# A change to a kernel

A Trainium2 kernel in raw Bass. Each change is traced through the code before it is run; then its result is given, and at the end why.

## The inputs

From the reference program:

~~~python
D_MODEL = 1024
BATCH = 1
SEQ = 512
DEPTH = 2
CTX_LEN = 256
GRID_W = 64
HA = 8
DH_A = 64
DV_A = 2 * DH_A
D_A = HA * DV_A
ROPE_BASE = 10000.0
Q_BLOCK = 128
F_GROUPS = 4
F_GROUP_W = 128
D_F = F_GROUPS * F_GROUP_W
HC = 8
HS_C = 64
D_C = HC * HS_C
LORA_W = 64
LORA_A = 64
LORA_G = 128
D_CS = 2 * D_C + 2 * LORA_W + 2 * LORA_A
D_CO = D_C + LORA_G
N_BRANCH = 3
D_FF = 2816
CONV_W = 3
LN_EPS = 1e-5
GN_EPS = HS_C * 1e-5
HEAD_NORM_EPS = 1e-5
IN_GROUPS = (('q', HA * 2 * DH_A), ('k', HA * 2 * DH_A), ('v', D_A), ('f', D_F),
             ('cs', D_CS), ('co', D_CO), ('gate', N_BRANCH * D_MODEL))
D_IN = 2 * HA * 2 * DH_A + D_A + D_F + D_CS + D_CO + N_BRANCH * D_MODEL
kernel_name = 'hybrid_diffattn_fnet_rwkv7_prefix_block'
_drawn_inputs = setup_inputs
def setup_inputs(seed: int = 0) -> dict:
    key = jax.random.key(seed)
    ks = iter(jax.random.split(key, 40))
    f32 = jnp.float32
    L, D = DEPTH, D_MODEL
    beta = (8.0 * DEPTH) ** -0.25
    def nrm(shape, scale):
        return scale * jax.random.normal(next(ks), shape, f32)
    def unif(shape, lo, hi):
        return jax.random.uniform(next(ks), shape, f32, lo, hi)
    return {
        'x': nrm((BATCH, SEQ, D), 1.0),
        'c': nrm((BATCH, D), 1.0),
        'ctx': nrm((BATCH, CTX_LEN, D), 1.0),
        'c_ctx': nrm((D,), 1.0),
        'ada_w': nrm((L, D, 6 * D), 0.5 * D ** -0.5),
        'ada_b': nrm((L, 6 * D), 0.01),
        'w_in': nrm((L, D, D_IN), D ** -0.5),
        'lam_qk': nrm((L, 4, DH_A), 0.1),
        'subln_g': 1.0 + nrm((L, DV_A), 0.02),
        'tshift_mu': unif((L, 2, D_CS + D_CO), 0.0, 0.5),
        'rw_w0': unif((L, 2, D_C), -5.0, 0.0),
        'rw_w2': nrm((L, 2, LORA_W, D_C), 0.5 * LORA_W ** -0.5),
        'rw_a0': nrm((L, 2, D_C), 0.5),
        'rw_a2': nrm((L, 2, LORA_A, D_C), 0.5 * LORA_A ** -0.5),
        'rw_g2': nrm((L, LORA_G, D_C), LORA_G ** -0.5),
        'rw_kk': 1.0 + nrm((L, D_C), 0.1),
        'rw_ka': 1.0 + nrm((L, D_C), 0.1),
        'rw_rk': nrm((L, HC, HS_C), 0.1),
        'rw_lnw': 1.0 + nrm((L, D_C), 0.02),
        'rw_lnb': nrm((L, D_C), 0.02),
        'w_pa': nrm((L, D_A, D), D_A ** -0.5),
        'w_pf': nrm((L, D_F, D), D_F ** -0.5),
        'w_pc': nrm((L, D_C, D), D_C ** -0.5),
        'w_o': nrm((L, D, D), beta * D ** -0.5),
        'ln1_g': 1.0 + nrm((L, D), 0.02),
        'ln1_b': nrm((L, D), 0.02),
        'ffn_up': nrm((L, D, 2 * D_FF), D ** -0.5),
        'ffn_conv': nrm((L, CONV_W, D_FF), CONV_W ** -0.5),
        'ffn_conv_b': nrm((L, D_FF), 0.02),
        'ffn_down': nrm((L, D_FF, D), beta * D_FF ** -0.5),
        'ln2_g': 1.0 + nrm((L, D), 0.02),
        'ln2_b': nrm((L, D), 0.02),
    }
def setup_inputs(seed=0):
    import zlib
    import numpy as np
    out = dict(_drawn_inputs(seed))
    spreads = {}
    factors = {'ctx': 3.386,
     'ada_b': 8.0,
     'lam_qk': 8.0,
     'subln_g': 43.045,
     'rw_w2': 8.0,
     'rw_a0': 6.398,
     'rw_a2': 7.756,
     'rw_kk': 8.0,
     'rw_ka': 6.442,
     'rw_rk': 3.454,
     'rw_lnw': 64.0,
     'rw_lnb': 52.939,
     'ffn_conv_b': 21.412}
    for name, (base, spread) in spreads.items():
        noise = np.random.default_rng([zlib.crc32(name.encode()), seed]).standard_normal(out[name].shape)
        drawn = base * np.exp(spread * noise) if base else spread * noise
        out[name] = __import__('jax').numpy.asarray(drawn.astype(out[name].dtype))
    for name, factor in factors.items():
        out[name] = (out[name] * factor).astype(out[name].dtype)
    return out
~~~

## The kernel

This version passes the check below. Parts that the changes do not touch are left out, as marked.

~~~python
import math
from contextlib import ExitStack, contextmanager
import numpy as np
import concourse.bass as bass
from concourse import mybir
F32 = mybir.dt.float32
I32 = mybir.dt.int32
F32R = mybir.dt.float32r
ALU = mybir.AluOpType
ACT = mybir.ActivationFunctionType
AX = mybir.AxisListType
P = 128
D_MODEL, SEQ, CTX_LEN, DEPTH, GRID_W = 1024, 512, 256, 2, 64
TOK = SEQ + CTX_LEN
KT = D_MODEL // P
LT, CT = SEQ // P, CTX_LEN // P
NT = LT + CT
HA, DH_A, DV = 8, 64, 128
# ... lines 19 to 45 left out
def tables():
# ... lines 47 to 62 left out
    tok = np.arange(SEQ)
# ... lines 64 to 71 left out
    for name, n in (("dft_lat", SEQ), ("dft_ctx", CTX_LEN)):
        k = np.arange(n)
        at = 2 * np.pi * (np.outer(k, k) % n) / n
        s = 1.0 / math.sqrt(n * F_GROUP_W)
        both = np.stack([np.cos(at) * s, -np.sin(at) * s])
# ... lines 77 to 79 left out
def stage(nc, done=None):
    sems = {}
    def sem(name):
        if name not in sems:
            sems[name] = nc.alloc_semaphore(nc.get_next_instruction_name() + "_" + name)
        return sems[name]
    with nc.Block(no_gpsimd_drain=True) as block:
        yield block, sem
    if sems:
        nc.clear_and_free_semaphores(list(sems.values()))
# ... lines 90 to 95 left out
def program(nc, A, out):
    with ExitStack() as top:
        def sb(scope, name, shape, dt=F32):
            return scope.enter_context(nc.sbuf_tensor(nc.get_next_instruction_name() + "_" + name, shape, dt))
        ps = top.enter_context(nc.psum_tensor("ps", [P, 4096], F32))
        bank = lambda b, n=512, o=0: ps[:, b * 512 + o:b * 512 + o + n]
# ... lines 102 to 134 left out
        def ada_copy(act, sem, u, b):
# ... lines 136 to 138 left out
            for j in range(4):
                m = act.activation(ada_row[32 * j:32 * j + 2, :], ps[32 * j:32 * j + 2, b * 512:(b + 1) * 512], ACT.Copy)
# ... lines 141 to 158 left out
        with ExitStack() as sc, stage(nc) as (block, sem):
# ... lines 160 to 183 left out
            def _(sp):
                for dst, at, n, src in row_src:
                    sp.dma_start(dst[at:at + n, :], src).then_inc(sem("rows_in"), 16)
                sp.dma_start(x[:, 0:LT, :], A["x"].rearrange("b (t p) d -> p (b t) d", p=P)).then_inc(sem("x_in"), 16)
                sp.dma_start(x[:, LT:NT, :], A["ctx"].rearrange("b (t p) d -> p (b t) d", p=P)).then_inc(sem("x_in"), 16)
# ... lines 189 to 217 left out
            def _(dve):
# ... lines 219 to 231 left out
                for l in range(DEPTH):
# ... lines 233 to 235 left out
                    dve.tensor_tensor(nlam[l][:, :], lexp[:, l, 1:2], lexp[:, l, 0:1], ALU.subtract).then_inc(sem("half"), 1)
                    dve.tensor_tensor(mu_own[l][:, :], a[:, PA["mu0"]:PA["mu0"] + 15], a[:, PA["mu1"]:PA["mu1"] + 15],
                                      ALU.add).then_inc(sem("half"), 1)
                    dve.wait_ge(sem("half"), 2 * l + 2)
# ... lines 240 to 242 left out
        def norm(l, i_shift, i_scale, nt, h):
            lat, ctx = LT, nt - LT
            n_tok = nt * P
            with ExitStack() as sc, stage(nc) as (block, sem):
# ... lines 247 to 285 left out
                def _(act):
                    act.wait_ge(sem("var"), 1)
                    act.activation(rs[:, 0:nt], rs[:, 0:nt], ACT.Sqrt).then_inc(sem("std"), 1)
                    for j in range(KT):
# ... lines 290 to 292 left out
                        for s, (at, n) in enumerate(BOTH if ctx else LAT):
                            m = act.activation(hf[:, j % 3, at:at + n], bank(2 * (j % 4), n, at), ACT.Identity, bias=sh(j, s), scale=sl(j, s))
# ... lines 295 to 310 left out
        def split_hi(act, sem, rings, n, kt=KT):
# ... lines 312 to 315 left out
            act.activation(rings[1][:, n % n_split, 0:kt, :], rings[0][:, n % n_raw, 0:kt, :], ACT.Copy).then_inc(sem("w_hi"), 1)
        def split_lo(eng, sem, rings, n, kt=KT):
# ... lines 318 to 321 left out
        def fm_product(pe, dst, w, a, ks, kt, widths):
            for k in ks:
                for i, (wi, ai) in enumerate(((0, 0), (0, 1), (1, 0))):
                    for at, n in widths:
                        m = pe.matmul(dst[:, at:at + n], w[wi][:, k, :], a[ai][:, k, at:at + n],
# ... lines 327 to 331 left out
        BOTH = ((0, SEQ), (SEQ, CTX_LEN))
        LAT = ((0, SEQ),)
        def rwkv_inputs(l, h, last):
            mains = (R_W, R_A, 0, 1, 2, 3, R_G, 10, 11, 12, 13, 4, 5, 6, 7)
            N = len(mains)
# ... lines 337 to 339 left out
            with ExitStack() as s2, stage(nc) as (block, sem):
# ... lines 341 to 357 left out
                width = lambda t: sum(w for _, w in seqs(t))
# ... lines 359 to 363 left out
                def _(sp):
# ... lines 365 to 373 left out
                    for n in range(N):
# ... lines 375 to 393 left out
                    if ada:
                        ada_load(sp, sem, ring, N, ada[N])
                    store(N - 3)
                    store_lora(6)
                    store(N - 2)
                    store_lora(7)
                    store(N - 1)
# ... lines 401 to 404 left out
                    for i in range(3):
                        sp.wait_ge(sem(f"rv_out{i}"), 16 * len(range(7 + (i - 7) % 3, N, 3)))
# ... lines 407 to 410 left out
                def _(pe):
                    def beside(p):
                        if p in LORA:
                            i = LORA[p]
                            which, t, (at, n) = i // 8, i // 2 % 4, BOTH[i % 2]
# ... lines 416 to 423 left out
                            for d in range(2):
                                r = slice(64 * d, 64 * d + 64)
                                m = pe.matmul(bank(4 + d, n), wl[which][r, t * P:(t + 1) * P], wa[r, which, at:at + n], start=True, stop=True)
                            m.then_inc(sem("lora_mm"), 1)
                        if p in SUMS:
# ... lines 429 to 432 left out
                            for at, n in BOTH:
                                m = pe.matmul(side[0:HC, at:at + n], hd[:, t, :], kk[:, t, at:at + n], start=t == 0, stop=t == CTILES - 1)
                            if t == CTILES - 1:
                                m.then_inc(sem("kk_ss"), 1)
                        if p in SPREAD:
# ... lines 438 to 442 left out
                            for at, n in BOTH:
                                m = pe.matmul(side[:, at:at + n], hdT[:, t, :], inv[:, at:at + n], start=True, stop=True)
                            m.then_inc(sem("spread"), 1)
                    for n in range(N):
# ... lines 447 to 457 left out
                    if ada:
                        ada_step(pe, sem, ring, N, 6)
                        ada_flip(pe, sem, 1, 7)
                    beside(2 * N)
                @block.scalar
                def _(act):
                    def beside(p):
                        if p in LORA:
                            i = LORA[p]
                            which, t, (at, n) = i // 8, i // 2 % 4, BOTH[i % 2]
# ... lines 468 to 470 left out
                            for d in range(2):
                                m = act.activation(lo[:, i // 2 % 2, d, at:at + n], bank(4 + d, n), ACT.Sigmoid,
# ... lines 473 to 478 left out
                    for n in range(N):
                        if n + 1 < N:
# ... lines 481 to 486 left out
                        act.activation(raw(n)[:, 0:w], p_of(n)[:, 0:w], ACT.Copy,
# ... lines 488 to 503 left out
                def _(pool):
                    for n in range(N):
                        split_lo(pool, sem, rings, n)
                @block.vector
                def _(dve):
# ... lines 509 to 511 left out
                    for n in range(N):
                        t = mains[n]
                        if n == N - 1:
                            normed(1)
                        dve.wait_ge(sem("own"), n + 1)
                        for i, (at, w) in enumerate(seqs(t)):
                            o, p = raw(n)[:, at:at + w], p_of(n)[:, at:at + w]
                            dve.scalar_tensor_tensor(o[:, 1:w], p[:, 0:w - 1], pa[l][:, PA["mu0"] + t:PA["mu0"] + t + 1],
                                                     o[:, 1:w], ALU.mult, ALU.add).then_inc(sem(f"prev{i}"), 1)
                        for i, (at, w) in enumerate(seqs(t)):
                            o, p = raw(n)[:, at:at + w], p_of(n)[:, at:at + w]
                            dve.wait_ge(sem(f"prev{i}"), n + 1 if i == 0 else sum(len(seqs(mains[j])) > 1 for j in range(n + 1)))
# ... lines 524 to 533 left out
                        if n == N - 2:
# ... lines 535 to 539 left out
        def rwkv_scan(l, s2, h, last):
# ... lines 541 to 563 left out
            at = [(SEQ, SEQ + P), (SEQ + P, SEQ)] + [(g * P, SEQ - P - g * P) for g in range(LT)]
            want = [not last] * CT + [True] * LT
            n_fm = [6 if w else 5 for w in want]
            n_pr = [6 if w else 4 for w in want]
            before = lambda n, g, d: 2 * sum(n[:g]) + d * n[g]
            y_before = lambda g: 2 * sum(want[:g])
# ... lines 570 to 575 left out
            ends = [sum(p <= s for p, _ in pieces) for s in range(len(slots))]
# ... lines 577 to 598 left out
            rows = lambda i: slice(64 * i, 64 * i + 64)
            side = lambda ap, n_lv, odd: ap.rearrange("p (n w b) -> p n w b", w=2, b=LEVELS[n_lv + 1])[:, :, odd, :]
            state_of = lambda g, q: S[(2 * g + q) % 3]
            with stage(nc) as (block, sem):
                @block.sync
                def _(sp):
# ... lines 605 to 607 left out
                    def inputs(g):
                        for d in range(2):
                            r = slice(at[g][d], at[g][d] + P)
                            raw_of = lambda i: raw_d[:, i:i + CTILES, r]
                            if g:
                                sp.wait_ge(sem("fm"), before(n_fm, g - 1, d) + n_fm[g - 1])
                                if want[g - 1]:
                                    sp.wait_ge(sem(f"rk_out{d}"), 16 * sum(want[:g]))
# ... lines 616 to 621 left out
                            if want[g]:
                                if sum(want[:g]) >= 2:
# ... lines 624 to 626 left out
                    def put_rk(g):
                        for d in range(2):
                            sp.wait_ge(sem("rk"), y_before(g) + d + 1)
                            sp.dma_start(rk_d[:, d, :, at[g][d]:at[g][d] + P], g3(rk[d][:, :])).then_inc(sem(f"rk_out{d}"), 16)
                    def put_y(g):
                        for d in range(2):
                            sp.wait_ge(sem("Ysum"), y_before(g) + d + 1)
                            sp.dma_start(y_d[:, d, :, at[g][d]:at[g][d] + P], g3(yo[d][:, :])).then_inc(sem(f"y_out{d}"), 16)
# ... lines 635 to 641 left out
                    for s, (j, _, widths) in enumerate(slots):
                        if s + 3 < len(slots):
                            load(s + 3)
                        w = sum(w for _, w in widths)
# ... lines 646 to 662 left out
                    for d in range(2):
                        sp.wait_ge(sem(f"y_out{d}"), 16 * sum(want))
                        sp.wait_ge(sem(f"rk_out{d}"), 16 * sum(want))
# ... lines 666 to 700 left out
                                pe.wait_ge(sem("S"), 2 * g)
# ... lines 702 to 806 left out
                            pe.wait_ge(sem("S"), 2 * g + q) if g or q else None
# ... lines 808 to 848 left out
                                    pe.wait_ge(sem("S"), 2 * g + 2)
# ... lines 850 to 868 left out
                def _(act):
                    def copy_pieces(g, *points):
                        for p in points:
                            for i, s, (c0, n_c), ks in parts[span[p, g][0]:span[p, g][1]]:
                                if ks[-1] == KT - 1:
# ... lines 874 to 876 left out
                                    act.activation(res[:, s % 2, c0:c0 + n_c], bank(6 + i % 2, n_c), ACT.Copy,
# ... lines 878 to 895 left out
                    for g in range(N_G):
                        for d in range(2):
                            for n_tm, (b, dst) in enumerate(((0, Kttm), (1, Btm), (2, Ktm), (3, Vtm))):
                                act.wait_ge(sem("tmm"), 8 * g + 4 * d + n_tm + 1)
                                act.activation(dst[d][:, :], bank(b), ACT.Copy).then_inc(sem("tm"), 1)
                            copy_pieces(g, f"prod{d}", f"turn{d}")
                        for n_lv in range(5):
                            for d in range(2):
# ... lines 904 to 906 left out
                                act.activation(side(Y[d][:, :], n_lv, d), side(bank(4 + d), n_lv, d), ACT.Copy).then_inc(sem(f"Y{d}"), 1)
# ... lines 908 to 910 left out
                        for d in range(2):
                            act.wait_ge(sem("MVmm"), 2 * g + d + 1)
                            act.activation(MV[d][:, :], bank(d), ACT.Copy).then_inc(sem("MV"), 1)
                        copy_pieces(g, "W1")
                        for d in range(2):
                            act.wait_ge(sem("W2mm"), 2 * g + d + 1)
                            for q in range(2):
                                r = rows(chunk_of(d, q))
                                act.activation(W2s[q][r, :], ps[r, (4 + d) * 512:(5 + d) * 512], ACT.Copy).then_inc(sem("W2"), 1)
# ... lines 920 to 922 left out
                        if want[g]:
                            for d in range(2):
# ... lines 925 to 927 left out
                                act.activation(yo[d][:, :], bank(4 + d), ACT.Copy).then_inc(sem("YR"), 1)
                        copy_pieces(g, "S1", "end")
                @block.vector
                def _(dve):
                    def sums(g, d):
                        n = 2 * g + d
                        rev = slice(None, None, -1) if d else slice(None)
# ... lines 935 to 954 left out
                    def scaled(g, d):
# ... lines 956 to 966 left out
                        if want[g]:
                            dve.wait_ge(sem("exp"), 4 * n + 4)
                            dve.wait_ge(sem(f"r{d}"), 16 * (sum(want[:g]) + 1))
# ... lines 970 to 982 left out
                    for g in range(N_G):
# ... lines 984 to 1030 left out
                        half = lambda b: ps[:, b * 512:(b + 2) * 512].rearrange("p (b c) -> p b c", b=2)[:, :, 0:256]
                        for q in range(2):
                            S_q, S_n = state_of(g, q), state_of(g, q + 1)
                            if q:
                                dve.wait_ge(sem("S"), 2 * g + q)
# ... lines 1036 to 1040 left out
                                    dve.wait_ge(sem("S"), 2 * g)
# ... lines 1042 to 1049 left out
                            dve.tensor_tensor(U[q][:, :].rearrange("p (b c) -> p b c", b=2), half(0),
# ... lines 1051 to 1054 left out
                            dve.tensor_tensor(s_n, s_n, half(2), ALU.add).then_inc(sem("S"), 1)
                            if q == 0 and g + 1 < N_G:
                                scaled(g + 1, 1)
                        if want_y:
                            for d in range(2):
# ... lines 1060 to 1062 left out
                                dve.tensor_tensor(y, y, half(2 * d).rearrange("p i (t c) -> p t i c", t=CTILES), ALU.add).then_inc(sem("Ysum"), 1)
        def rwkv_output(l, oc, last):
            seqs = LAT if last else BOTH
            n_tok = SEQ if last else TOK
            with ExitStack() as sc, stage(nc) as (block, sem):
# ... lines 1068 to 1085 left out
                def _(pool):
                    for t in range(CTILES):
                        pool.wait_ge(sem(f"in{t}"), 48)
                        pool.tensor_tensor(oc[:, t, 0:n_tok], yd[:, 0, t, 0:n_tok], yd[:, 1, t, 0:n_tok], ALU.add).then_inc(sem("y"), 1)
                        r = rkd[:, 0, t, 0:n_tok]
                        pool.tensor_tensor(r, r, rkd[:, 1, t, 0:n_tok], ALU.add).then_inc(sem("rk_sum"), 1)
                        pool.wait_ge(sem("rk_sum"), t + 1)
                        pool.tensor_scalar(r, r, col("rk", t), None, ALU.mult).then_inc(sem("rk"), 1)
                @block.tensor
                def _(pe):
                    pe.wait_ge(sem("g2"), 32)
                    for t in range(CTILES):
                        def by(dst, stat, mov, name):
                            for at, n in seqs:
                                m = pe.matmul(dst[:, at:at + n], stat, mov[:, at:at + n], start=True, stop=True)
                            m.then_inc(sem(name), 1)
                        if t:
                            pe.wait_ge(sem("done"), t)
                        pe.wait_ge(sem("y"), t + 1)
                        by(pr(0), blkones[:, :], oc[:, t, :], "mean")
                        by(pr(1), g2[:, t * P:(t + 1) * P], gd, "gate")
                        pe.wait_ge(sem("rk"), t + 1)
                        by(pr(2), blkones[:, :], rkd[:, 0, t, :], "bonus")
                        pe.wait_ge(sem("sq"), t + 1)
                        by(pr(3), blkones[:, :], sq[:, t % 2, :], "var")
                @block.scalar
                def _(act):
                    for t in range(CTILES):
                        act.wait_ge(sem("yc"), t + 1)
                        act.activation(sq[:, t % 2, 0:n_tok], yc[:, t % 2, 0:n_tok], ACT.Square).then_inc(sem("sq"), 1)
                        act.wait_ge(sem("v"), t + 1)
                        act.activation(sq[:, t % 2, 0:n_tok], sq[:, t % 2, 0:n_tok], ACT.Sqrt).then_inc(sem("std"), 1)
                        act.wait_ge(sem("yn"), t + 1)
                        act.activation(yc[:, t % 2, 0:n_tok], yc[:, t % 2, 0:n_tok], ACT.Identity, bias=col("lnb", t),
                                       scale=col("lnw", t)).then_inc(sem("yl"), 1)
                @block.vector
                def _(dve):
                    steps = [0]
                    def link(ins):
                        steps[0] += 1
                        ins.then_inc(sem("dve"), 1)
                        dve.wait_ge(sem("dve"), steps[0])
                    for t in range(CTILES):
                        c, s, y = yc[:, t % 2, 0:n_tok], sq[:, t % 2, 0:n_tok], oc[:, t, 0:n_tok]
                        dve.wait_ge(sem("mean"), t + 1)
                        dve.scalar_tensor_tensor(c, pr(0), -1.0 / HS_C, y, ALU.mult, ALU.add).then_inc(sem("yc"), 1)
                        dve.wait_ge(sem("bonus"), t + 1)
                        dve.wait_ge(sem("yc"), t + 1)
                        link(dve.tensor_tensor(y, pr(2), vf[:, t, 0:n_tok], ALU.mult))
                        dve.wait_ge(sem("var"), t + 1)
                        dve.tensor_scalar(s, pr(3), 1.0 / HS_C, GN_EPS, ALU.mult, ALU.add).then_inc(sem("v"), 1)
                        dve.wait_ge(sem("std"), t + 1)
                        link(dve.reciprocal(s, s))
                        dve.tensor_tensor(c, c, s, ALU.mult).then_inc(sem("yn"), 1)
                        dve.wait_ge(sem("yl"), t + 1)
                        link(dve.tensor_tensor(y, y, c, ALU.add))
                        dve.wait_ge(sem("gate"), t + 1)
                        dve.tensor_tensor(y, y, pr(1), ALU.mult).then_inc(sem("done"), 1)
        def attention(l, oa, last):
            nq = LT if last else NT
            q_seqs = LAT if last else BOTH
            q_tok = SEQ if last else TOK
            units = [(j, u) for j in range(HA) for u in range(nq)]
            N = len(units)
            score = lambda n, c, w, o=0: ps[:, ((2 * n + c) % 3) * 1024 + o:((2 * n + c) % 3) * 1024 + o + w]
            aT_ps = lambda a, b: ps[:, 3072 + a:3072 + b]
# ... lines 1152 to 1158 stand in the diff
                ss = sb(so, "ss", [P, N])
                with ExitStack() as sc, stage(nc) as (block, sem):
                    rope = sb(sc, "rope", [P, 2, SEQ])
                    qp = sb(sc, "q_plain", [P, 2, TOK])
                    kp = sb(sc, "k_plain", [P, 2, TOK])
                    vp = sb(sc, "v_fm", [P, 2, TOK])
                    qr = sb(sc, "q_rot", [P, 2, SEQ])
                    kr = sb(sc, "k_rot", [P, 2, SEQ])
                    vt = sb(sc, "v_tm", [P, 2, NT, P])
                    shuf = sb(sc, "shuf", [P, 2, SEQ])
                    rcos = sb(sc, "rcos", [P, 2, SEQ])
                    E = sb(sc, "E", [P, 3, 2, TOK])
                    mx = sb(sc, "mx", [P, 3, 2])
                    rec = sb(sc, "rec", [P, 3])
                    ratio = sb(sc, "ratio", [P, 3])
                    at = sb(sc, "a_T", [P, 2, TOK])
                    sq = sb(sc, "o_sq", [P, 2, NT, P])
                    swap = list(range(16, 32)) + list(range(16))
                    @block.sync
                    def _(sp):
                        sp.dma_start(rope[:, :, :], A["rope"]).then_inc(sem("rope"), 16)
                        for j in range(HA):
                            if j >= 2:
                                sp.wait_ge(sem("s1_mm"), (j - 1) * nq)
                                sp.wait_ge(sem("v_mm"), j - 1)
                                sp.wait_ge(sem("rot"), 2 * (j - 1))
                            sp.dma_start(qp[:, j % 2, 0:q_tok], proj_d[J_Q + j, :, 0:q_tok]).then_inc(sem(f"q_in{j % 2}"), 16)
                            sp.dma_start(kp[:, j % 2, :], proj_d[J_K + j]).then_inc(sem(f"k_in{j % 2}"), 16)
# ... lines 1187 to 1255 stand in the diff
                            act.wait_ge(sem("v_mm"), j + 1)
                            act.activation(vt[:, j % 2, :, :].rearrange("p t d -> p (t d)"), aT_ps(0, TOK), ACT.Copy).then_inc(sem("vt"), 1)
# ... lines 1258 to 1284 stand in the diff
                    def _(pool):
                        def rotate(j):
                            for i in range(2):
                                n = 2 * j + i
                                pool.wait_ge(sem(f"{'qk'[i]}_in{j % 2}"), 16 * (j // 2 + 1))
                                if n >= 2:
                                    pool.wait_ge(sem("rot"), n - 1)
                                pool.tensor_tensor(rcos[:, i, :], (qp, kp)[i][:, j % 2, 0:SEQ], rope[:, 0, :], ALU.mult).then_inc(sem("rcos"), 1)
                                pool.wait_ge(sem("rcos"), n + 1)
                                pool.wait_ge(sem("shuf"), n + 1)
                                pool.tensor_tensor(shuf[:, i, :], shuf[:, i, :], rope[:, 1, :], ALU.mult).then_inc(sem("rsin"), 1)
                                pool.wait_ge(sem("rsin"), n + 1)
                                if j >= 2:
                                    pool.wait_ge(sem("s1_mm"), (j - 1) * nq)
                                pool.tensor_tensor((qr, kr)[i][:, j % 2, :], shuf[:, i, :], rcos[:, i, :], ALU.add).then_inc(sem("rot"), 1)
                        pool.wait_ge(sem("rope"), 16)
                        rotate(0)
                        for j in range(HA):
                            if j + 1 < HA:
                                rotate(j + 1)
                            if j >= 2:
                                pool.wait_ge(sem("ss"), j - 1)
                            for u in range(nq):
                                pool.wait_ge(sem("o_read"), j * nq + u + 1)
                                o = oq[:, j * nq + u, :]
                                m = pool.tensor_tensor(sq[:, j % 2, u, :], o, o, ALU.mult)
                            m.then_inc(sem("sq"), 1)
                    @block.vector
                    def _(dve):
                        def shuffle(j):
                            for i in range(2):
                                n = 2 * j + i
                                dve.wait_ge(sem(f"{'qk'[i]}_in{j % 2}"), 16 * (j // 2 + 1))
                                if n >= 2:
                                    dve.wait_ge(sem("rot"), n - 1)
                                dve.stream_shuffle(shuf[:, i, :], (qp, kp)[i][:, j % 2, 0:SEQ], swap).then_inc(sem("shuf"), 1)
                        def maximum(n, c):
                            w = n_keys(units[n][1])
                            if n >= 3 and c == 0:
                                dve.wait_ge(sem("exp1"), n - 2)
                            dve.wait_ge(sem(f"s{c}_mm"), n + 1)
                            dve.tensor_reduce(mx[:, n % 3, c:c + 1], score(n, c, w), AX.X, ALU.max, negate=True).then_inc(sem(f"max{c}"), 1)
                        def combine(n):
                            w = n_keys(units[n][1])
                            dve.wait_ge(sem("exp0"), n + 1)
                            dve.wait_ge(sem("exp1"), n + 1)
                            dve.reciprocal(rec[:, n % 3:n % 3 + 1], sm[:, n, 1:2]).then_inc(sem("rec"), 1)
                            dve.wait_ge(sem("rec"), n + 1)
                            dve.scalar_tensor_tensor(ratio[:, n % 3:n % 3 + 1], sm[:, n, 0:1], nlam[l][:, :], rec[:, n % 3:n % 3 + 1],
                                                     ALU.mult, ALU.mult).then_inc(sem("ratio"), 1)
                            dve.wait_ge(sem("ratio"), n + 1)
                            dve.scalar_tensor_tensor(E[:, n % 3, 1, 0:w], E[:, n % 3, 1, 0:w], ratio[:, n % 3:n % 3 + 1], E[:, n % 3, 0, 0:w],
                                                     ALU.mult, ALU.add).then_inc(sem("a"), 1)
# ... lines 1338 to 1364 stand in the diff
                    p_of = lambda j: ps[:, (j % 4) * 1024:(j % 4) * 1024 + q_tok]
                    @block.vector
                    def _(dve):
                        dve.scalar_tensor_tensor(rr[:, :], sm[:, :, 0], HEAD_EPS, sm[:, :, 0], ALU.mult, ALU.mult).then_inc(sem("eps"), 1)
                        dve.wait_ge(sem("eps"), 1)
                        dve.scalar_tensor_tensor(rr[:, :], ss[:, :], 1.0 / DV, rr[:, :], ALU.mult, ALU.add).then_inc(sem("ms"), 1)
                        dve.wait_ge(sem("std"), 1)
                        dve.reciprocal(rr[:, :], rr[:, :]).then_inc(sem("rec"), 1)
                        dve.wait_ge(sem("rec"), 1)
                        for j in range(HA):
                            o = oq[:, j * nq:(j + 1) * nq, :]
                            dve.tensor_tensor(o, o, bc(rr[:, j * nq:(j + 1) * nq], P, 2), ALU.mult).then_inc(sem("on"), 1)
                    @block.tensor
                    def _(pe):
                        for j in range(HA):
                            pe.wait_ge(sem("on"), j + 1)
                            if j >= 4:
                                pe.wait_ge(sem("oa"), j - 3)
                            for u in range(nq):
                                m = pe.transpose(p_of(j)[:, u * P:(u + 1) * P], oq[:, j * nq + u, :], ident[:, :])
                            m.then_inc(sem("oT"), 1)
                    @block.scalar
                    def _(act):
                        act.wait_ge(sem("ms"), 1)
                        act.activation(rr[:, :], rr[:, :], ACT.Sqrt).then_inc(sem("std"), 1)
                        for j in range(HA):
                            act.wait_ge(sem("oT"), j + 1)
                            act.activation(oa[:, j, 0:q_tok], p_of(j), ACT.Copy, scale=subln[l][:, :]).then_inc(sem("oa"), 1)
        def fourier(l, of, last):
            seqs = LAT if last else BOTH
            n_tok = SEQ if last else TOK
            nt = n_tok // P
            with ExitStack() as sc, stage(nc) as (block, sem):
                dw = sb(sc, "dft_w", [P, 2 * P])
                dl = sb(sc, "dft_lat", [P, 2, LT, SEQ])
                dc = sb(sc, "dft_ctx", [P, 2, CT, CTX_LEN])
                f = sb(sc, "f", [P, F_GROUPS, TOK])
                z = sb(sc, "z", [P, 2, NT, 2 * P])
                @block.sync
                def _(sp):
                    sp.dma_start(f[:, :, 0:n_tok], proj_d[J_F:J_F + F_GROUPS, :, 0:n_tok].rearrange("j p n -> p j n")).then_inc(sem("f"), 16)
                    sp.dma_start(dw[:, :], A["dft_w"]).then_inc(sem("dft"), 16)
                    sp.dma_start(dl[:, :, :, :], A["dft_lat"]).then_inc(sem("dft"), 16)
                    sp.dma_start(dc[:, :, :, :], A["dft_ctx"]).then_inc(sem("dft"), 16)
                @block.tensor
                def _(pe):
                    pe.wait_ge(sem("f"), 16)
                    pe.wait_ge(sem("dft"), 48)
                    for j in range(F_GROUPS):
                        for t in range(nt):
                            if j and t % 2 == 0:
                                pe.wait_ge(sem("z"), 3 * (j - 1) + t // 2 + 1 if nt == 6 else 2 * (j - 1) + t // 2 + 1)
                            m = pe.matmul(ps[:, 1024 + t * 256:1280 + t * 256], f[:, j, t * P:(t + 1) * P], dw[:, :],
                                          start=True, stop=True)
                            if t % 2:
                                m.then_inc(sem("zmm"), 1)
                        pe.wait_ge(sem("z"), (nt // 2) * (j + 1))
                        if j:
                            pe.wait_ge(sem("of"), j)
                        for i in range(2 * LT):
                            m = pe.matmul(bank(6), z[:, j % 2, i % LT, (i // LT) * P:(i // LT + 1) * P], dl[:, i // LT, i % LT, :],
                                          start=i == 0, stop=i == 2 * LT - 1)
                        if not last:
                            for i in range(2 * CT):
                                m = pe.matmul(bank(7, 256), z[:, j % 2, LT + i % CT, (i // CT) * P:(i // CT + 1) * P], dc[:, i // CT, i % CT, :],
                                              start=i == 0, stop=i == 2 * CT - 1)
# ... lines 1431 to 1440 left out
                def _(act):
                    for j in range(F_GROUPS):
                        act.wait_ge(sem("ofmm"), j + 1)
                        act.activation(of[:, j, 0:n_tok], ps[:, 3072:3072 + n_tok], ACT.Copy).then_inc(sem("of"), 1)
        def merge(l, b, w_name, o, kt, y, last):
            seqs = LAT if last else BOTH
            n_tok = SEQ if last else TOK
            with ExitStack() as sc, stage(nc) as (block, sem):
                rings = weight_rings(sc, 3, 2)
                pair = sb(sc, "o_hi", [P, kt, TOK], F32R), sb(sc, "o_lo", [P, kt, TOK], F32R)
# ... lines 1451 to 1463 left out
                def _(pe):
                    for j in range(KT):
# ... lines 1466 to 1468 left out
                        for k in range(kt):
                            if j == 0:
                                pe.wait_ge(sem("o_lo"), k + 1)
                            m = fm_product(pe, p_of(j), slot(rings, j), pair, (k,), kt, seqs)
                        m.then_inc(sem("w_used"), 1)
                @block.scalar
                def _(act):
                    split_hi(act, sem, rings, 0, kt)
                    for k in range(kt):
                        act.activation(pair[0][:, k, 0:n_tok], o[:, k, 0:n_tok], ACT.Copy).then_inc(sem("o_hi"), 1)
# ... lines 1479 to 1485 left out
                def _(dve):
                    for k in range(kt):
                        dve.wait_ge(sem("o_hi"), k + 1)
                        dve.tensor_tensor(pair[1][:, k, 0:n_tok], o[:, k, 0:n_tok], pair[0][:, k, 0:n_tok].bitcast(F32),
                                          ALU.subtract).then_inc(sem("o_lo"), 1)
                    for j in range(KT):
                        dve.wait_ge(sem("w_used"), j + 1)
                        dve.wait_ge(sem("gate"), j + 1)
                        if b and j >= 2:
                            dve.wait_ge(sem("sum"), j - 1)
                        dve.tensor_tensor(out_of(j), gt[:, j % 3, 0:n_tok], p_of(j), ALU.mult).then_inc(sem("gated"), 1)
                        if b:
                            dve.wait_ge(sem("gated"), j + 1)
                            dve.tensor_tensor(y[:, j, 0:n_tok], y[:, j, 0:n_tok], out_of(j), ALU.add).then_inc(sem("sum"), 1)
# ... lines 1500 to 1503 left out
        def gate_rows(sc, l, i_mod, streams):
            g = sb(sc, "gate_row", [P, 2, D_MODEL])
            with ExitStack() as s2, stage(nc) as (block, sem):
# ... lines 1507 to 1522 left out
                def _(act):
                    for s in range(streams):
                        act.wait_ge(sem("row"), s + 1)
                        act.activation(g[:, s, :], ps[:, s * 1024:(s + 1) * 1024], ACT.Copy)
            return g
        def out_proj(l, y, last):
            nt = LT if last else NT
# ... lines 1530 to 1554 left out
        def norm_tail(block, sem, sc, nt, p_of, gate, tmp, lg, lb, wait_x):
# ... lines 1556 to 1559 left out
            def _(dve):
# ... lines 1561 to 1563 left out
                def first(t):
# ... lines 1565 to 1567 left out
                    dve.tensor_tensor(tmp[:, t % 2, :], p_of(t), gate[:, t // LT, :], ALU.mult).then_inc(sem("z1"), 1)
# ... lines 1569 to 1600 left out
        def ffn(l, hf, h, last):
            seqs = LAT if last else BOTH
            n_tok = SEQ if last else TOK
            nt = n_tok // P
            with ExitStack() as s2, stage(nc) as (block, sem):
# ... lines 1606 to 1623 left out
                def _(act):
                    def own(j):
# ... lines 1626 to 1628 left out
                        act.activation(cv[:, j % 2, 0:n_tok], p_of(2 * j), ACT.Copy, scale=tap(1, j)).then_inc(sem("own"), 1)
# ... lines 1630 to 1646 left out
                def _(dve):
                    def conv(j):
                        dve.wait_ge(sem("own"), j + 1)
                        for i, (at, n) in enumerate(seqs):
                            o, p = cv[:, j % 2, at:at + n], p_of(2 * j)[:, at:at + n]
                            dve.scalar_tensor_tensor(o[:, 1:n], p[:, 0:n - 1], tap(0, j), o[:, 1:n], ALU.mult, ALU.add).then_inc(sem(f"prev{i}"), 1)
                        for i, (at, n) in enumerate(seqs):
                            o, p = cv[:, j % 2, at:at + n], p_of(2 * j)[:, at:at + n]
# ... lines 1655 to 1664 left out
        def ffn_down(l, hf, last):
            nt = LT if last else NT
            with ExitStack() as sc:
                gate = gate_rows(sc, l, 5, 1 if last else 2)
                with stage(nc) as (block, sem):
# ... lines 1670 to 1721 left out
                    def _(dve):
                        dve.wait_ge(sem("ln"), 32)
                        for n in range(2):
                            c = slice(n * 512, (n + 1) * 512)
                            for t in range(nt):
# ... lines 1727 to 1730 left out
                                dve.tensor_tensor(part[:, i % 2, :], bank(t), gate[:, t // LT, c], ALU.mult).then_inc(sem("z1"), 1)
# ... lines 1732 to 1764 left out
        for l in range(DEPTH):
# ... lines 1766 to 1786 left out
            with ExitStack() as sc:
                hf = sb(sc, "hf", [P, FT, SEQ if last else TOK])
                with ExitStack() as s2:
                    h = activation_pair(s2)
                    norm(l, 3, 4, LT if last else NT, h)
                    ffn(l, hf, h, last)
                ffn_down(l, hf, last)
        with stage(nc) as (block, sem):
            @block.sync
            def _(sp):
                sp.dma_start(out.rearrange("b (t p) d -> p (b t) d", p=P), x[:, 0:LT, :]).then_inc(sem("out"), 16)
# ... lines 1798 to 1801 left out
def kernel(**inputs):
# ... lines 1803 to 1812 left out
    out = nc.dram_tensor("out_0", (1, SEQ, D_MODEL), _mybir.dt.float32, kind="ExternalOutput").ap()
# ... lines 1814 to 1816 left out
~~~

## The check

Each version is built for the chip and then run in the instruction-level simulator with its race detector on. The run must end, and the outputs must be finite and agree with the reference within bounds. A version can fail by a data race, a semaphore race, a deadlock, NaN or inf, wrong values, a read of memory that it has not written, or a refusal by the build. The simulator fills memory that was never written with NaN and refuses most reads of bytes that still belong to an earlier tile.

## Change 1, to the kernel above

~~~diff
--- before.py
+++ after.py
@@ -1152,7 +1152,6 @@
             o_ps = bank(7, P, 384)
             n_keys = lambda u: TOK if u < LT else CTX_LEN
             k_tiles = lambda u: range(NT) if u < LT else range(LT, NT)
-            n_lat = lambda n: sum(1 for _, u in units[:n] if u < LT)
             with ExitStack() as so:
                 oq = sb(so, "o_tm", [P, N, P])
                 sm = sb(so, "sm", [P, N, 2])
@@ -1187,69 +1186,71 @@
                             sp.dma_start(vp[:, j % 2, :], proj_d[J_V + j]).then_inc(sem(f"v_in{j % 2}"), 16)
                     @block.tensor
                     def _(pe):
-                        def v_turn(j, n_read):
+                        def v_turn(j, n_turned):
                             pe.wait_ge(sem(f"v_in{j % 2}"), 16 * (j // 2 + 1))
-                            if n_read:
-                                pe.wait_ge(sem("o_read"), n_read)
+                            if n_turned:
+                                pe.wait_ge(sem("aT"), n_turned)
                             for t in range(NT):
                                 m = pe.transpose(aT_ps(t * P, (t + 1) * P), vp[:, j % 2, t * P:(t + 1) * P], ident[:, :])
                             m.then_inc(sem("v_mm"), 1)
-                        def scores(n):
+                        def ready(n):
                             j, u = units[n]
                             if u == 0:
                                 pe.wait_ge(sem("rot"), 2 * j + 2)
                                 pe.wait_ge(sem(f"q_in{j % 2}"), 16 * (j // 2 + 1))
                                 pe.wait_ge(sem(f"k_in{j % 2}"), 16 * (j // 2 + 1))
-                            qs = slice(u * P, (u + 1) * P)
+                        def scores(pair):
+                            for n, c in pair:
+                                if c == 0:
+                                    ready(n)
                             half = lambda c: slice(c * DH_A, (c + 1) * DH_A)
-                            k0 = SEQ if u < LT else 0
-                            if n >= 2:
-                                pe.wait_ge(sem("exp1"), n - 1)
-                            if u < LT:
-                                pe.matmul(score(n, 0, SEQ), qr[half(0), j % 2, qs], kr[half(0), j % 2, :], start=True, stop=True)
-                                if n >= 1:
-                                    pe.wait_ge(sem("exp0"), n)
-                                pe.matmul(score(n, 1, SEQ), qr[half(1), j % 2, qs], kr[half(1), j % 2, :], start=True, stop=True)
-                            pe.matmul(score(n, 0, CTX_LEN, k0), qp[half(0), j % 2, qs], kp[half(0), j % 2, SEQ:TOK],
-                                      start=True, stop=True).then_inc(sem("s0_mm"), 1)
-                            if n >= 1:
-                                pe.wait_ge(sem("exp0"), n)
-                            pe.matmul(score(n, 1, CTX_LEN, k0), qp[half(1), j % 2, qs], kp[half(1), j % 2, SEQ:TOK],
-                                      start=True, stop=True).then_inc(sem("s1_mm"), 1)
+                            for n, c in pair:
+                                j, u = units[n]
+                                if u < LT:
+                                    pe.matmul(score(n, c, SEQ), qr[half(c), j % 2, u * P:(u + 1) * P], kr[half(c), j % 2, :],
+                                              start=True, stop=True)
+                            for n, c in pair:
+                                j, u = units[n]
+                                pe.matmul(score(n, c, CTX_LEN, SEQ if u < LT else 0), qp[half(c), j % 2, u * P:(u + 1) * P],
+                                          kp[half(c), j % 2, SEQ:TOK], start=True, stop=True).then_inc(sem(f"s{c}_mm"), 1)
                         def turn(n, n_v):
                             j, u = units[n]
                             pe.wait_ge(sem("a"), n + 1)
                             pe.wait_ge(sem("vt"), n_v)
                             if n:
-                                pe.wait_ge(sem("o_read"), n)
+                                pe.wait_ge(sem("aT"), n)
                             for i in range(len(k_tiles(u))):
+                                if i == 4 and n:
+                                    pe.wait_ge(sem("o_read"), n)
                                 m = pe.transpose(aT_ps(i * P, (i + 1) * P), E[:, n % 3, 1, i * P:(i + 1) * P], ident[:, :])
-                                if i == min(4, len(k_tiles(u))) - 1:
-                                    m.then_inc(sem("aT_lo_mm"), 1)
-                            if u < LT:
-                                m.then_inc(sem("aT_hi_mm"), 1)
+                            m.then_inc(sem("aT_mm"), 1)
                         def values(n):
                             j, u = units[n]
                             kts = k_tiles(u)
-                            pe.wait_ge(sem("aT_lo"), n + 1)
-                            pe.wait_ge(sem("aT_hi"), n_lat(n + 1))
+                            pe.wait_ge(sem("aT"), n + 1)
+                            if n:
+                                pe.wait_ge(sem("o_read"), n)
                             for i, kt in enumerate(kts):
                                 m = pe.matmul(o_ps, at[:, n % 2, i * P:(i + 1) * P], vt[:, j % 2, kt, :],
                                               start=i == 0, stop=i == len(kts) - 1)
                             m.then_inc(sem("o"), 1)
                         pe.wait_ge(sem("rope"), 16)
-                        scores(0)
+                        scores(((0, 0),))
                         v_turn(0, 0)
-                        scores(1)
+                        scores(((0, 1), (1, 0)))
                         n_v = 1
                         for n, (j, u) in enumerate(units):
+                            if n + 1 < N:
+                                pe.wait_ge(sem("exp0"), n + 1)
+                                pe.wait_ge(sem("exp1"), n + 1)
+                                scores(((n + 1, 1), (n + 2, 0)) if n + 2 < N else ((n + 1, 1),))
+                            if n:
+                                values(n - 1)
                             turn(n, n_v)
-                            if n + 2 < N:
-                                scores(n + 2)
-                            values(n)
                             if u == 1 and j + 1 < HA:
                                 v_turn(j + 1, n + 1)
                                 n_v += 1
+                        values(N - 1)
                     @block.scalar
                     def _(act):
                         def v_copy(j):
@@ -1258,27 +1259,24 @@
                         def soft(n, c):
                             w = n_keys(units[n][1])
                             if n >= 3 and c == 0:
-                                act.wait_ge(sem("aT_lo_mm"), n - 2)
-                                if n_lat(n - 2):
-                                    act.wait_ge(sem("aT_hi_mm"), n_lat(n - 2))
+                                act.wait_ge(sem("aT_mm"), n - 2)
                             act.wait_ge(sem(f"max{c}"), n + 1)
                             act.activation(E[:, n % 3, c, 0:w], score(n, c, w), ACT.Exp, bias=mx[:, n % 3, c:c + 1],
                                            accum_out=sm[:, n, c:c + 1]).then_inc(sem(f"exp{c}"), 1)
                         soft(0, 0)
+                        v_copy(0)
                         soft(0, 1)
-                        v_copy(0)
+                        soft(1, 0)
                         for n, (j, u) in enumerate(units):
-                            w = min(n_keys(u), 512)
+                            w = n_keys(u)
                             if n + 1 < N:
-                                soft(n + 1, 0)
-                            act.wait_ge(sem("aT_lo_mm"), n + 1)
+                                soft(n + 1, 1)
+                            act.wait_ge(sem("aT_mm"), n + 1)
                             if n >= 2:
                                 act.wait_ge(sem("o"), n - 1)
-                            act.activation(at[:, n % 2, 0:w], aT_ps(0, w), ACT.Copy).then_inc(sem("aT_lo"), 1)
-                            if n + 1 < N:
-                                soft(n + 1, 1)
-                            act.wait_ge(sem("o"), n + 1)
-                            act.activation(oq[:, n, :], o_ps, ACT.Copy).then_inc(sem("o_read"), 1)
+                            act.activation(at[:, n % 2, 0:w], aT_ps(0, w), ACT.Copy).then_inc(sem("aT"), 1)
+                            if n + 2 < N:
+                                soft(n + 2, 0)
                             if u == 1 and j + 1 < HA:
                                 v_copy(j + 1)
                     @block.gpsimd
@@ -1338,27 +1336,27 @@
                         def square_sums(j):
                             dve.wait_ge(sem("sq"), j + 1)
                             dve.reduce_sum(ss[:, j * nq:(j + 1) * nq], sq[:, j % 2, 0:nq, :], AX.X).then_inc(sem("ss"), 1)
+                        def o_copy(n):
+                            dve.wait_ge(sem("o"), n + 1)
+                            dve.tensor_copy(oq[:, n, :], o_ps).then_inc(sem("o_read"), 1)
                         dve.wait_ge(sem("rope"), 16)
                         shuffle(0)
-                        for n in range(2):
-                            maximum(n, 0)
-                            maximum(n, 1)
-                        combine(0)
+                        maximum(0, 0)
+                        maximum(0, 1)
+                        maximum(1, 0)
                         for n, (j, u) in enumerate(units):
-                            if u < LT:
-                                dve.wait_ge(sem("aT_hi_mm"), n_lat(n + 1))
-                                if n >= 2:
-                                    dve.wait_ge(sem("o"), n - 1)
-                                dve.tensor_copy(at[:, n % 2, 512:TOK], aT_ps(512, TOK)).then_inc(sem("aT_hi"), 1)
+                            combine(n)
                             if n + 1 < N:
-                                combine(n + 1)
+                                maximum(n + 1, 1)
+                            if n:
+                                o_copy(n - 1)
                             if n + 2 < N:
                                 maximum(n + 2, 0)
-                                maximum(n + 2, 1)
                             if u == 0 and j + 1 < HA:
                                 shuffle(j + 1)
                             if u == 2 and j:
                                 square_sums(j - 1)
+                        o_copy(N - 1)
                         square_sums(HA - 1)
                 with ExitStack() as sc, stage(nc) as (block, sem):
                     rr = sb(sc, "orr", [P, N])
~~~

### Trace

1. Hunks in order.
   - `n_lat` is deleted.
   - PE: `v_turn` waits on `aT` instead of `o_read`. `scores` takes pairs of (n, c). `turn` signals a single `aT_mm` and waits `o_read` only before tile 4. `values` waits `aT` and `o_read`. The loop becomes scores, `values(n - 1)`, `turn(n)`, `v_turn`.
   - ACT: `soft` waits `aT_mm`. One copy of up to 768 columns fills `at` and signals `aT`. The `oq` copy is gone.
   - DVE: `o_copy` takes over the `oq` copy, and the `aT_hi` copy is gone. The maxima are staggered.

2. PSUM map. `score` uses slot (2n+c)%3, two banks each, in banks 0-5. `aT_ps(0, TOK)` is columns 3072-3839: bank 6 whole, plus bank 7 columns 0-255. `o_ps = bank(7, P, 384)` is bank 7 columns 384-511. So `o_ps` and the tail of `aT_ps` share bank 7.

3. Is a score slot overwritten early? Opening: (0,0), (0,1), (1,0) take slots 0, 1, 2. At trip n the pair (n+1,1), (n+2,0) takes the slots last held by (n,0) and (n,1). Both `pe.wait_ge(sem("exp0"), n + 1)` and the `exp1` wait stand before it, and each exp follows its max. At n=0 slots 0 and 1 are free after exp0=1, exp1=1. At n=N-2 only (N-1,1) is issued. The two members use different row halves but separate banks, so within a pair no two row tiles write one bank. This holds.

4. Inputs. `ready` runs only for c==0, and c==1 of the same unit is always later on PE. SP and Pool reuse `qp`/`qr` after `s1_mm` reaches (j-1)*nq. The c=0 matmul of each unit is issued before its c=1, and the Trainium skill's TensorE page says matmuls complete in program order, so this count still covers both maps.

5. E and mx. `soft(n,0)` writes E[n%3] after `aT_mm` >= n-2, that is after turn(n-3), whose `a` wait covers the combine reads. `maximum(n,0)` waits `exp1` >= n-2, and exp0 of n-3 precedes that on ACT: for n=3, exp0 of unit 0 is issued before `soft(0, 1)`. The `max` of c=1 comes later on DVE. These close.

6. Deadlock, middle trip n.
   - PE scores need exp0 and exp1 = n+1, issued by ACT at trips n-2 and n-1.
   - DVE combine(n) needs the same, and `maximum(n + 1, 1)` needs the PE scores of trip n.
   - PE `values(n-1)` needs aT=n from ACT trip n-1, and o_read=n-1 from DVE trip n-1.
   - DVE `o_copy(n-1)` then gets o=n. PE turn(n) needs a=n+1, aT=n and, at i==4, o_read=n.
   - ACT trip n needs max1=n+2, then aT_mm=n+1, then o>=n-1 (values(n-2), PE trip n-1). Its `soft(n+2,0)` needs max0=n+3, from DVE trip n.

   No cycle appears. The last trip runs values(N-2), turn(N-1), values(N-1), and `o_copy(N - 1)` precedes `square_sums(HA - 1)`, so Pool can finish its squares. `rotate(j+1)` needs o_read = j*nq, given at DVE trip j*nq ahead of `shuffle(j + 1)`, while PE needs the rotation only at trip (j+1)*nq-2.

7. `at` and `vt` reuse. ACT writes at[n%2] after o >= n-1, so values(n-2) is done. `v_copy(j+1)` writes vt[(j+1)%2], last read by the final unit of j-1. It follows the copy at u==1, n=j*nq+1, which waited o >= j*nq, covering that unit. Safe.

8. Bank 7, ordinary trips. Turn(n) touches bank 7 only from i=4, after o_read=n, so `o_copy(n-1)` has finished reading. ACT's 768-column copy follows aT_mm. `values(n)` waits aT=n+1, so ACT has left bank 7. A context unit has two tiles and stays in bank 6, and its `values(n)` still waits o_read=n. No overlap.

9. Bank 7, trips with a v turn. At n=1 (j=0, u=1) PE runs `v_turn(1, 2)`: aT>=2, then six transposes over banks 6 and 7, then v_mm=2. The transposes themselves are safe, since turn(1) passed the o_read>=1 wait. ACT then runs `v_copy(1)`, which waits v_mm>=2 and reads `aT_ps(0, TOK)`, banks 6 and 7, signalling `vt`. What holds PE back from bank 7 until that read ends?

10. PE at trip 2: exp0>=3, exp1>=3, scores of (3,1) and (4,0), then `values(1)`. ACT issues exp0 of unit 2 as `soft(1 + 1, 0)`... the count needs care: exp0=3 is `soft(2,0)`, issued at ACT trip 0, and exp1=3 is `soft(2,1)`, issued at ACT trip 1. Both precede `v_copy(1)`, which stands at the end of ACT trip 1.

11. `values(1)` then waits aT>=2, already met before v_turn, and o_read>=1, met inside turn(1). Neither depends on `v_copy(1)`. The only wait on it is `pe.wait_ge(sem("vt"), n_v)` in `turn(2)`, which now comes after `values(1)`. So PE writes bank 7 columns 384-511, all partitions, while ACT may still read bank 7 columns 0-255. The removed order was values(n), then v_turn, then the next turn with its `vt` wait, so no PE write to bank 7 fell between v_turn and the `vt` wait.

12. Does disjointness of columns rescue it? The skill's PSUM page says a TensorE write and a ScalarE read in the same bank and quadrant collide even at different columns, and that guarding must be by bank. DVE `o_copy(1)` after `values(1)` is likewise unordered with `v_copy(1)`, and read against read collides too. The pair recurs at every u==1 with j<7. The opening is clean: `v_turn(0, 0)` is followed by turn(0), which waits vt>=1 before any `values`.

13. Likelihood of real overlap. PE has scores to run before `values(1)`, while ACT has at most `soft(3,0)` before `v_copy(1)`. In plain timing the read may well end first, so only a check based on ordering would see it. The data would be right in that case.

14. Operand legality. `dve.tensor_copy(oq[:, n, :], o_ps)` is fp32 PSUM to SBUF with one PSUM input. The ACT read spans two banks, as the kept `v_copy` does. `n_lat` has no printed use left.

15. Weighing: deadlock, slot reuse and uninitialised reads all close. One fault stays open: ACT's `v_copy(j+1)` read of bank 7 against PE's `values(n)` write to it, ordered by nothing at u==1. The forecast is a race report for a PSUM bank conflict. The remaining doubt is whether the detector judges by bank and by ordering rather than by bytes or actual time.

Verdict before the run: it fails with a data race (chance of passing: 24 in 100).

### Result

The version failed with a data race.

~~~text
PsumBankConflict: PSUM bank conflict (core 0): Activation READ(ps) and the earlier PE WRITE(ps) both use PSUM bank 7, partitions 0-31, and nothing orders them: the earlier instruction is PE instruction #9269 and engine Activation is only synchronized with PE instructions through #9260.
Prior Instruction I-13526 :  PE Matmult out=[dt.float32@ps_set+3968:[[4096, 128], [1, 128]]] in=[dt.float32@I-13377_v_tm_set+640:[[1536, 128], [1, 128]], dt.float32@I-13384_a_T_set+1408:[[1536, 128], [1, 128]]] start_tensor_calc=False stop_tensor_calc=True tile_size=(128, 128) tile_position=(0, 0)  update:S[I-13494_o]++1
Current Instruction I-14537 : ACT Activation wait:S[I-13404_v_mm]>=2 out=[dt.float32@I-13377_v_tm_set+768:[[1536, 128], [1, 768]]] in=[dt.float32@ps_set+3072:[[4096, 128], [1, 768]], 0, 1, 0] func=ActivationFunctionType.Copy  update:S[I-13471_vt]++1
~~~

## Trying a fix

Step 11 found this: PE #9269, writing `ps+3968` with `o` update, is the last matmul of `values(1)`; ACT's `v_mm>=2` read is `v_copy(1)`. The `vt` wait must precede `values(n - 1)`; inside `values` it would also need `n_v` passed.

~~~diff
--- before.py
+++ after.py
@@ -1246,4 +1246,5 @@
                                 scores(((n + 1, 1), (n + 2, 0)) if n + 2 < N else ((n + 1, 1),))
                             if n:
+                                pe.wait_ge(sem("vt"), n_v)
                                 values(n - 1)
                             turn(n, n_v)
~~~

Every `values(n - 1)` now follows the latest `v_copy`, so its bank 7 writes, and the `o_copy` after them, are ordered behind that read. The new wait closes no cycle: `v_copy(j + 1)` needs `v_mm` and, through `soft(n + 2, 0)`, scores and `o` counts that PE issued in the same trip as `v_turn`, one trip earlier. `values(N - 1)` follows the last such wait. A second, hidden ordering fault is the remaining risk. Chance of passing: 90 in 100.

The patched version passed the check.

The run confirms that the added `vt` wait is enough to pass the check; the patched version was not run on a chip. The patch cures the fault: `values(n - 1)`, and `o_copy(n - 1)` behind it, come after the latest `v_copy`. It gives up the overlap of that `v_copy` with the value matmuls after each `v_turn`. The `vt` wait kept in `turn` now repeats the added one, except at n = 0. A wait inside `values` would not have needed `n_v` passed: `values` is defined in the same function that assigns `n_v` and could read it there.

## Why change 1 failed

Between two engines PSUM is guarded by bank and partition group, so disjoint columns are no protection; the conflict report applies that rule to accesses of two engines that nothing orders. Before the change, the next PE write to bank 7 after a `v_turn` lay behind the `vt` wait of the next `turn`.

A chip could be harmed: the Trainium skill's PSUM page says a TensorE write and a ScalarE read in one bank and quadrant collide even at disjoint columns, with error 1004 and wrong data read. Whether they overlap there is not run.

The trace in hindsight. The forecast before the first run was right, and steps 9 to 12 decided it. They hold: the report names the pair that step 11 left open.

Step 13 guessed at timing ("the read may well end first"); the report lists the PE write as the earlier instruction, and the check reports missing order. Step 15's doubt about bytes against banks is settled: the checker judges by bank.

Step 12 named a second pair, the DVE read in `o_copy(1)` against `v_copy(1)`. No message shows it, but the code of the failing version leaves it unordered. The patched version orders it too, since `o_copy(1)` waits for `values(1)`, which now waits for `vt`.

To carry over. When a software-pipelining change moves a PSUM write ahead of the step that used to wait, list every other engine's access to any column of that bank in the same partition group that may still be running, and check that some chain of waits orders the moved write after it.
